# A change to a kernel

A Trainium2 kernel in Tile for eight cores. Each change is traced through the code before it is run; then its result is given, and at the end why.

## The inputs

From the reference program:

~~~python
D_MODEL = 1024
BATCH = 1
SEQ = 1024
DEPTH = 1
CHUNK = 64
POOL_GROUPS = 4
POOL_WINDOWS = (2, 4, 8, 16)
POOL_WIDTH = D_MODEL // 2
POOL_GROUP_DIM = POOL_WIDTH // POOL_GROUPS
SB_HEAD_DIM = 64
SB_HEADS = D_MODEL // 128
SB_WIDTH = SB_HEADS * SB_HEAD_DIM
SB_BLOCK = 128
MEM_LEN = 256
X_HEADS = 4
X_HEAD_DIM = D_MODEL // 16
X_WIDTH = X_HEADS * X_HEAD_DIM
N_BRANCHES = 3
D_FF = -(-8 * D_MODEL // (3 * 256)) * 256
RMS_EPS = 1e-6
IN_WIDTH = POOL_WIDTH + 3 * SB_WIDTH + X_WIDTH + N_BRANCHES * D_MODEL
kernel_name = "hybrid_pool_stickbreak_memx_block"
_drawn_inputs = setup_float32
def setup_float32(seed: int = 0) -> dict:
    key = jax.random.key(0)
    ks = jax.random.split(key, 20)
    f32 = jnp.float32
    def nrm(k, shape, fan_in):
        return jax.random.normal(k, shape, f32) * (fan_in ** -0.5)
    def gain(k, shape):
        return 1.0 + 0.02 * jax.random.normal(k, shape, f32)
    L = DEPTH
    return {
        "x": jax.random.normal(ks[0], (BATCH, SEQ, D_MODEL), f32),
        "mem": jax.random.normal(ks[1], (BATCH, MEM_LEN, D_MODEL), f32),
        "norm_mix_pre": gain(ks[2], (L, D_MODEL)),
        "w_in": nrm(ks[3], (L, D_MODEL, IN_WIDTH), D_MODEL),
        "w_pool_mix": nrm(ks[4], (L, POOL_GROUPS, POOL_GROUP_DIM, POOL_GROUP_DIM), POOL_GROUP_DIM),
        "pool_scale": gain(ks[5], (L, POOL_WIDTH)),
        "w_pool_o": nrm(ks[6], (L, POOL_WIDTH, D_MODEL), POOL_WIDTH),
        "w_sb_o": nrm(ks[7], (L, SB_WIDTH, D_MODEL), SB_WIDTH),
        "norm_mem": gain(ks[8], (L, D_MODEL)),
        "w_mem_kv": nrm(ks[9], (L, D_MODEL, 2 * X_WIDTH), D_MODEL),
        "w_x_o": nrm(ks[10], (L, X_WIDTH, D_MODEL), X_WIDTH),
        "w_out": nrm(ks[11], (L, D_MODEL, D_MODEL), D_MODEL),
        "norm_mix_post": gain(ks[12], (L, D_MODEL)),
        "norm_ffn_pre": gain(ks[13], (L, D_MODEL)),
        "w_ffn_in": nrm(ks[14], (L, D_MODEL, 2 * D_FF), D_MODEL),
        "w_ffn_out": nrm(ks[15], (L, D_FF, D_MODEL), D_FF),
        "norm_ffn_post": gain(ks[16], (L, D_MODEL)),
    }
def setup_float32(seed=0):
    import zlib
    import numpy as np
    out = dict(_drawn_inputs(seed))
    spreads = {}
    factors = {'norm_mix_pre': 2.971,
     'pool_scale': 11.564,
     'norm_mem': 8.0,
     'norm_mix_post': 3.515,
     'norm_ffn_pre': 3.311,
     'norm_ffn_post': 17.547}
    for name, (base, spread) in spreads.items():
        noise = np.random.default_rng([zlib.crc32(name.encode()), seed]).standard_normal(out[name].shape)
        drawn = base * np.exp(spread * noise) if base else spread * noise
        out[name] = __import__('jax').numpy.asarray(drawn.astype(out[name].dtype))
    for name, factor in factors.items():
        out[name] = (out[name] * factor).astype(out[name].dtype)
    return out
def setup_inputs():
    return {k: jnp.asarray(v).astype(jnp.bfloat16) for k, v in setup_float32(0).items()}
~~~

## The kernel

This version passes the check below.

~~~python
from contextlib import ExitStack
from concourse import mybir, bass
BF = mybir.dt.bfloat16
F32 = mybir.dt.float32
FR = mybir.dt.float32r
A = mybir.ActivationFunctionType
OP = mybir.AluOpType
AX = mybir.AxisListType
G8 = [list(range(8))]
EPS = 1e-6
DFF = 2816
FO = 352
FT = ((0, 128), (128, 128), (256, 96))
def input_shard_spec():
    return {}
def kernel(tc, ins, outs):
    nc = tc.nc
    pid = nc.partition_id()
    x_d, mem_d = ins["x"][0], ins["mem"][0]
    w_in, w_mkv = ins["w_in"][0], ins["w_mem_kv"][0]
    w_fi, w_fo = ins["w_ffn_in"][0], ins["w_ffn_out"][0]
    with ExitStack() as es:
        P = es.enter_context(tc.sbuf_pool(name="p", bufs=1))
        W = es.enter_context(tc.sbuf_pool(name="w", bufs=2))
        PS = es.enter_context(tc.psum_pool(name="ps", bufs=2))
        def bank(name, tag, bufs, shape=(128, 512), dt=F32):
            return PS.tile(list(shape), dt, name=name, tag=tag, bufs=bufs)
        def mm_bank(shape=(128, 512), dt=F32):
            return bank("mm", "mm", 2, shape, dt)
        def z_bank(shape=(128, 512), dt=F32):
            return bank("z", "z", 4, shape, dt)
        def acc_bank(shape=(128, 512), dt=F32):
            return bank("acc", "acc", 2, shape, dt)
        def kview(ap):
            return ap.rearrange("(k p) n -> p k n", p=128)
        ld = nc.sync.dma_start
        x_all = P.tile([128, 8, 1024], BF, name="x_all", tag="xa")
        early = P.tile([128, 8192], BF, name="early", tag="e16")
        def eview(i, n, pat, **kw):
            return early[:, i:i + n].rearrange(pat, **kw)
        wqk = eview(0, 1024, "p (k n) -> p k n", k=8)
        wvp = eview(1024, 1024, "p (k n) -> p k n", k=8)
        nT = eview(2048, 1024, "p (k w f) -> p k w f", k=8, w=2)
        xp = eview(3072, 1024, "p (h m) -> p h m", h=4)
        xpT = eview(4096, 1024, "p (h m) -> p h m", h=8)
        wmT = eview(5120, 512, "p (g m) -> p g m", g=4)
        wps = eview(5632, 512, "p (g m) -> p g m", g=4)
        wpo = eview(6144, 512, "p (g m) -> p g m", g=4)
        wmix = eview(6656, 512, "p (g m) -> p g m", g=4)
        gcol = P.tile([128, 8], BF, name="gcol")
        def ldx(t):
            ld(out=x_all[:, t, :], in_=x_d[t * 128:(t + 1) * 128, :])
        ldx(0)
        ldx(1)
        nc.scalar.dma_start(out=gcol[:], in_=ins["norm_mix_pre"][0].rearrange("(k p) -> p k", p=128))
        ldx(2)
        ldx(3)
        for j in range(2):
            ld(out=wqk[:, :, j * 64:(j + 1) * 64], in_=kview(w_in[:, bass.ds(512 + j * 512 + pid * 64, 64)]))
        ldx(4)
        ldx(5)
        ld(out=wvp[:, :, 0:64], in_=kview(w_in[:, bass.ds(1536 + pid * 64, 64)]))
        ld(out=wvp[:, :, 64:128], in_=kview(w_in[:, bass.ds(pid * 64, 64)]))
        ldx(6)
        ldx(7)
        memb = P.tile([128, 2, 2, 1024], BF, name="memb", tag="t2")
        mem_t, mn = memb[:, 0], memb[:, 1]
        ld(out=mem_t, in_=mem_d.rearrange("(t p) d -> p t d", p=128))
        gmem = P.tile([128, 8], BF, name="gmem")
        ld(out=gmem[:], in_=ins["norm_mem"][0].rearrange("(k p) -> p k", p=128))
        wt1 = P.tile([128, 8, 768], BF, name="wt1", tag="t1")
        wmkv, wxq = wt1[:, :, 0:512], wt1[:, :, 512:768]
        ld(out=wmkv, in_=kview(w_mkv))
        wg = P.tile([128, 8, 3, 128], BF, name="wg")
        for b in range(3):
            ld(out=wg[:, :, b, :], in_=kview(w_in[:, bass.ds(2304 + b * 1024 + pid * 128, 128)]))
        ld(out=wxq, in_=kview(w_in[:, 2048:2304]))
        ld(out=wmix[:], in_=ins["w_pool_mix"][0].rearrange("g c d -> c g d"))
        pscol = P.tile([128, 4], BF, name="pscol")
        ld(out=pscol[:], in_=ins["pool_scale"][0].rearrange("(k p) -> p k", p=128))
        ld(out=wpo[:], in_=kview(ins["w_pool_o"][0][:, bass.ds(pid * 128, 128)]))
        wxo = P.tile([128, 2, 128], BF, name="wxo")
        ld(out=wxo[:], in_=kview(ins["w_x_o"][0][:, bass.ds(pid * 128, 128)]))
        wsb = P.tile([128, 4, 128], BF, name="wsb")
        for r in range(8):
            ld(out=wsb[r * 16:(r + 1) * 16, :, :], in_=ins["w_sb_o"][0][r * 64:(r + 1) * 64, bass.ds(pid * 128, 128)].rearrange("(c p) n -> p c n", p=16))
        g2col = P.tile([128, 8], BF, name="g2col")
        ld(out=g2col[:], in_=ins["norm_ffn_pre"][0].rearrange("(k p) -> p k", p=128))
        gpost = P.tile([128, 512], BF, name="gpost")
        gfin = P.tile([128, 512], BF, name="gfin")
        xres = [P.tile([128, 512], BF, name=f"xres{w}") for w in range(2)]
        for h in range(2):
            hp, hc = slice(h * 64, h * 64 + 64), slice(h * 512, h * 512 + 512)
            ld(out=gpost[hp, :], in_=ins["norm_mix_post"][0][hc].unsqueeze(0).broadcast_to([64, 512]))
            ld(out=gfin[hp, :], in_=ins["norm_ffn_post"][0][hc].unsqueeze(0).broadcast_to([64, 512]))
            for w in range(2):
                ld(out=xres[w][hp, :], in_=x_d[bass.ds(w * 512 + pid * 64, 64), hc])
        dummy = P.tile([128, 1], F32, name="dummy")
        nc.gpsimd.memset(dummy[:], 0.5)
        dout = P.tile([128, 1], F32, name="dout")
        nc.scalar.activation(dout[:], dummy[:], A.Softplus)
        idf = P.tile([128, 128], F32, name="idf")
        nc.gpsimd.memset(idf[:], 1.0)
        nc.gpsimd.affine_select(out=idf[:], in_=idf[:], pattern=[[1, 128]], compare_op=OP.is_equal, fill=0.0, base=0, channel_multiplier=-1)
        idb = P.tile([128, 128], BF, name="idb")
        nc.vector.tensor_copy(idb[:], idf[:])
        onesf = P.tile([128, 128], F32, name="onesf")
        nc.gpsimd.memset(onesf[:], 1.0)
        onesr = P.tile([128, 128], FR, name="onesr")
        nc.vector.tensor_copy(onesr[:], onesf[:])
        nonesr = P.tile([128, 128], FR, name="nonesr")
        nc.vector.tensor_scalar_mul(nonesr[:], onesf[:], -1.0)
        trif = P.tile([128, 128], F32, name="trif")
        nc.gpsimd.memset(trif[:], -1.0)
        nc.gpsimd.affine_select(out=trif[:], in_=trif[:], pattern=[[-1, 128]], compare_op=OP.is_ge, fill=0.0, base=0, channel_multiplier=1)
        ntri = P.tile([128, 128], FR, name="ntri")
        nc.vector.tensor_copy(ntri[:], trif[:])
        maskneg = P.tile([128, 128], BF, name="maskneg")
        nc.gpsimd.memset(maskneg[:], 0.0)
        nc.gpsimd.affine_select(out=maskneg[:], in_=maskneg[:], pattern=[[1, 128]], compare_op=OP.is_gt, fill=-1e30, base=0, channel_multiplier=-1)
        pair = P.tile([128, 128], F32, name="pair")
        nc.vector.tensor_scalar_mul(pair[:], idf[:], 1.0 / 1024)
        nc.vector.tensor_scalar_mul(pair[:, 0:64], idf[:, 0:64], 1.0 / 1024)
        pairx = P.tile([128, 128], F32, name="pairx")
        nc.gpsimd.memset(pairx[:], 0.0)
        for b0 in (64, -64):
            nc.gpsimd.affine_select(out=pairx[:], in_=pairx[:], pattern=[[1, 128]], compare_op=OP.not_equal, fill=1.0 / 1024, base=b0, channel_multiplier=-1)
        nc.vector.tensor_tensor(pair[:], pair[:], pairx[:], OP.add)
        nhalf = P.tile([128, 8], F32, name="nhalf")
        nc.gpsimd.memset(nhalf[:], -0.5)
        wtab = P.tile([128, 8], F32, name="wtab")
        for r in range(8):
            nc.gpsimd.memset(wtab[:, r:r + 1], float(2 << (r // 2)))
        wcol = P.tile([128, 2], F32, name="wcol")
        nc.vector.tensor_copy(wcol[:, 0:1], wtab[:, bass.ds(pid, 1)])
        nc.vector.reciprocal(wcol[:, 1:2], wcol[:, 0:1])
        dif = P.tile([128, 128], F32, name="dif")
        nc.gpsimd.iota(dif[:], pattern=[[1, 128]], base=0, channel_multiplier=-1, allow_small_or_imprecise_dtypes=True)
        tp1 = P.tile([128, 128], F32, name="tp1")
        nc.gpsimd.iota(tp1[:], pattern=[[1, 128]], base=1, channel_multiplier=0, allow_small_or_imprecise_dtypes=True)
        pm = P.tile([128, 128], F32, name="pm")
        nc.vector.tensor_scalar(pm[:], dif[:], wcol[:, 0:1], None, OP.is_lt)
        nc.vector.scalar_tensor_tensor(pm[:], dif[:], 0.0, pm[:], OP.is_ge, OP.mult)
        pmain = P.tile([128, 128], FR, name="pmain")
        nc.vector.scalar_tensor_tensor(pmain[:], pm[:], wcol[:, 1:2], idf[:], OP.mult, OP.subtract)
        nc.vector.tensor_scalar(tp1[:], tp1[:], wcol[:, 0:1], None, OP.min)
        nc.vector.reciprocal(tp1[:], tp1[:])
        nc.vector.tensor_tensor(tp1[:], pm[:], tp1[:], OP.mult)
        pfirst = P.tile([128, 128], FR, name="pfirst")
        nc.vector.tensor_tensor(pfirst[:], tp1[:], idf[:], OP.subtract)
        nc.vector.tensor_scalar(pm[:, 0:16], dif[:, 0:16], 128.0, wcol[:, 0:1], OP.add, OP.is_lt)
        pprev = P.tile([128, 16], FR, name="pprev")
        nc.vector.tensor_scalar(pprev[:], pm[:, 0:16], wcol[:, 1:2], None, OP.mult)
        xT = P.tile([128, 8, 1024], BF, name="xT", tag="xT")
        rbc = P.tile([128, 1024], F32, name="rbc")
        r_col = P.tile([128, 8], F32, name="r_col")
        ss = P.tile([128, 8], F32, name="ss")
        def stat(t, eng):
            junk = W.tile([128, 1024], BF, name="junk" + eng, bufs=1)
            if eng == "a":
                nc.scalar.activation(junk[:], x_all[:, t, :], A.Square, accum_out=ss[:, t:t + 1])
            else:
                nc.vector.scalar_tensor_tensor(junk[:], x_all[:, t, :], 1.0, x_all[:, t, :], OP.mult, OP.mult, accum_out=ss[:, t:t + 1])
        tps = {}
        def trans(w, t):
            if t == 0:
                tps[w] = [z_bank((128, 2, 512), BF) for _ in range(4)]
            for k in range(8):
                nc.tensor.transpose(tps[w][k // 2][:, k % 2, t * 128:(t + 1) * 128], x_all[:, w * 4 + t, k * 128:(k + 1) * 128], idb[:])
        def evac(w):
            for k in range(8):
                o = xT[:, k, w * 512:(w + 1) * 512]
                i = tps[w][k // 2][:, k % 2, :]
                if k % 8 in (1, 4, 6):
                    nc.scalar.activation(o, i, A.Copy, scale=gcolf[:, k:k + 1])
                else:
                    nc.vector.tensor_scalar_mul(o, i, gcolf[:, k:k + 1])
        def rstd_w(w):
            s4 = slice(w * 4, w * 4 + 4)
            nc.gpsimd.tensor_scalar(r_col[:, s4], ss[:, s4], 1.0 / 1024, EPS, OP.mult, OP.add)
            nc.gpsimd.tensor_tensor(r_col[:, s4], r_col[:, s4], nhalf[:, 0:4], OP.pow)
            rps = acc_bank()
            for t in range(4):
                dg = W.tile([128, 128], FR, name="dg")
                nc.vector.tensor_scalar_mul(dg[:], idf[:], r_col[:, w * 4 + t:w * 4 + t + 1])
                nc.tensor.matmul(rps[:, t * 128:(t + 1) * 128], lhsT=onesr[:], rhs=dg[:], start=True, stop=True)
            nc.vector.tensor_copy(rbc[:, w * 512:(w + 1) * 512], rps[:])
        qT = P.tile([64, 1024], FR, name="qT", tag="k0")
        kT = P.tile([64, 1024], FR, name="kT", tag="k1")
        V = P.tile([128, 8, 64], BF, name="V")
        pin = P.tile([128, 8, 64], FR, name="pin")
        ws = [slice(0, 512), slice(512, 1024)]
        def qk_mm(w):
            qk = mm_bank()
            for k in range(8):
                nc.tensor.matmul(qk[:], lhsT=wqk[:, k, :], rhs=xT[:, k, ws[w]], start=(k == 0), stop=(k == 7))
            return qk
        def qk_ev(w, qk):
            nc.vector.scalar_tensor_tensor(qT[:, ws[w]], qk[0:64, :], 0.125, rbc[0:64, ws[w]], OP.mult, OP.mult)
            nc.vector.tensor_tensor(kT[:, ws[w]], qk[64:128, :], rbc[64:128, ws[w]], OP.mult)
        def vp(w):
            vps = mm_bank((128, 4, 128))
            for t in range(4):
                for k in range(8):
                    nc.tensor.matmul(vps[:, t, :], lhsT=xT[:, k, w * 512 + t * 128:w * 512 + (t + 1) * 128], rhs=wvp[:, k, :], start=(k == 0), stop=(k == 7))
            rb = r_col[:, w * 4:w * 4 + 4].unsqueeze(2).broadcast_to([128, 4, 64])
            nc.vector.tensor_tensor(V[:, w * 4:w * 4 + 4, :], vps[:, :, 0:64], rb, OP.mult)
            nc.vector.tensor_tensor(pin[:, w * 4:w * 4 + 4, :], vps[:, :, 64:128], rb, OP.mult)
        gcolf = P.tile([128, 8], F32, name="gcolf")
        nc.vector.tensor_copy(gcolf[:], gcol[:])
        stat(0, "a")
        stat(1, "v")
        for t in range(4):
            trans(0, t)
        evac(0)
        stat(2, "a")
        stat(3, "v")
        trans(1, 0)
        trans(1, 1)
        qkA = qk_mm(0)
        rstd_w(0)
        qk_ev(0, qkA)
        stat(4, "a")
        trans(1, 2)
        trans(1, 3)
        vp(0)
        evac(1)
        stat(5, "v")
        stat(6, "a")
        stat(7, "v")
        wo = P.tile([128, 8, 1024], BF, name="wo", tag="xa")
        for kk in range(2):
            ld(out=wo[:, 4 * kk:4 * kk + 4, :], in_=kview(ins["w_out"][0][kk * 512:(kk + 1) * 512, :]))
        def z_into(ps, j, i):
            off = max(0, i * 128 - j * 512)
            nc.tensor.matmul(ps[:, off:512], lhsT=kT[:, i * 128:(i + 1) * 128], rhs=qT[:, j * 512 + off:(j + 1) * 512], start=True, stop=True)
            if i >= 4 * j:
                nc.tensor.matmul(ps[:, off:off + 128], lhsT=idb[:], rhs=maskneg[:], start=False, stop=True, skip_group_check=True)
            return off
        sp = {}
        sp_all = P.tile([128, 4608], FR, name="sp_all", tag="sp")
        spo = [0]
        def phase1(j, i):
            zp = z_bank()
            off = z_into(zp, j, i)
            s = sp_all[:, spo[0]:spo[0] + 512 - off]
            spo[0] += 512 - off
            nc.scalar.activation(s, zp[:, off:], A.Softplus)
            sp[j, i] = s
        oT = [P.tile([64, 512], BF, name=f"oT{j}") for j in range(2)]
        S = {}
        ops = {}
        def phase2_pre(j, i):
            top = 4 * j + 3
            pp = z_bank()
            off = z_into(pp, j, i)
            if i < top:
                nc.tensor.matmul(pp[:, off:], lhsT=nonesr[:], rhs=S[j][:, off:], start=False, stop=True, skip_group_check=True)
            nc.tensor.matmul(pp[:, off:], lhsT=ntri[:], rhs=sp[j, i], start=False, stop=True, skip_group_check=True)
            at = W.tile([128, 512], BF, name="at", bufs=3)
            nc.scalar.activation(at[:, off:], pp[:, off:], A.Exp)
            if i > 0:
                cur = P.tile([128, 512], FR, name=f"S{j}{i}", tag="S", bufs=2)
                noff = max(0, (i - 1) * 128 - j * 512)
                if noff < off:
                    nc.vector.memset(cur[:, noff:off].bitcast(F32), 0.0)
                if i == top:
                    nc.vector.tensor_copy(cur[:, off:], sp[j, i])
                else:
                    nc.vector.tensor_tensor(cur[:, off:], S[j][:, off:], sp[j, i], OP.add)
                S[j] = cur
            return at, off
        def phase2_av(j, i, at, off):
            top = 4 * j + 3
            if i == top:
                ops[j] = acc_bank((64, 512))
            nc.tensor.matmul(ops[j][:, off:], lhsT=V[:, i, :], rhs=at[:, off:], start=(i == top), stop=True, skip_group_check=True)
            if i == 0:
                nc.vector.tensor_copy(oT[j][:], ops[j][:])
        def gather(outp, inp, **kw):
            with tc.collective(replica_groups=G8, shared_outs=[outp], sems=1) as cc:
                (rs,) = cc.sems
                cc.remote_dma_broadcast_einops(outp, inp, remote_sem=rs, **kw)
                cc.wait_inc(rs, 16, acquire=[outp])
        mss = P.tile([128, 2], F32, name="mss")
        memT = P.tile([128, 8, 256], BF, name="memT", tag="k2")
        mr = P.tile([128, 2], F32, name="mr")
        mkT = P.tile([128, 2, 256], BF, name="mkT")
        mv = P.tile([128, 2, 256], BF, name="mv")
        def mem_stat():
            for t in range(2):
                junk = W.tile([128, 1024], BF, name="junkv", bufs=1)
                nc.vector.scalar_tensor_tensor(junk[:], mem_t[:, t, :], 1.0, mem_t[:, t, :], OP.mult, OP.mult, accum_out=mss[:, t:t + 1])
            nc.gpsimd.tensor_scalar(mr[:], mss[:], 1.0 / 1024, EPS, OP.mult, OP.add)
            nc.gpsimd.tensor_tensor(mr[:], mr[:], nhalf[:, 0:2], OP.pow)
            for t in range(2):
                nc.vector.tensor_scalar_mul(mn[:, t, :], mem_t[:, t, :], mr[:, t:t + 1])
        def mem_trans(t):
            tp = mm_bank((128, 8, 128), BF)
            for k in range(8):
                nc.tensor.transpose(tp[:, k, :], mn[:, t, k * 128:(k + 1) * 128], idb[:])
            nc.vector.tensor_tensor(memT[:, :, t * 128:(t + 1) * 128], tp[:], gmem[:].unsqueeze(2).broadcast_to([128, 8, 128]), OP.mult)
        def mem_k():
            ps = mm_bank((128, 2, 256))
            for c in range(2):
                for k in range(8):
                    nc.tensor.matmul(ps[:, c, :], lhsT=wmkv[:, k, c * 128:(c + 1) * 128], rhs=memT[:, k, :], start=(k == 0), stop=(k == 7))
            nc.vector.tensor_scalar_mul(mkT[:], ps[:], 0.125)
        def mem_v():
            ps = mm_bank((128, 2, 256))
            for c in range(2):
                for k in range(8):
                    nc.tensor.matmul(ps[:, c, :], lhsT=memT[:, k, c * 128:(c + 1) * 128], rhs=wmkv[:, k, 256:512], start=(k == 0), stop=(k == 7))
            nc.vector.tensor_copy(mv[:], ps[:])
        xqT = P.tile([128, 2, 128], BF, name="xqT")
        def own_rows():
            xv = xT[:].rearrange("p k (w f) -> p k w f", w=2)
            rv = rbc[:].rearrange("p (w f) -> p w f", w=2)
            for w in range(2):
                nc.vector.tensor_tensor(nT[:, :, w, :], xv[:, :, w, bass.ds(pid * 64, 64)], rv[:, w, bass.ds(pid * 64, 64)].unsqueeze(1).broadcast_to([128, 8, 64]), OP.mult)
        def xq():
            ps = mm_bank((128, 2, 128))
            for c in range(2):
                for k in range(8):
                    nc.tensor.matmul(ps[:, c, :], lhsT=wxq[:, k, c * 128:(c + 1) * 128], rhs=nT[:, k].rearrange("p w f -> p (w f)"), start=(k == 0), stop=(k == 7))
            nc.vector.tensor_copy(xqT[:], ps[:])
        xmax = P.tile([128, 4], F32, name="xmax")
        xsum = P.tile([128, 4], F32, name="xsum")
        xoT = P.tile([128, 2, 2, 64], BF, name="xoT")
        def x_soft(c):
            scs = []
            for e in range(2):
                sc = mm_bank((128, 256))
                ep = slice(e * 64, e * 64 + 64)
                nc.tensor.matmul(sc[:], lhsT=xqT[ep, c, :], rhs=mkT[ep, c, :], start=True, stop=True)
                scs.append(sc)
            for e in range(2):
                h = 2 * c + e
                nc.vector.reduce_max(xmax[:, h:h + 1], scs[e][:], axis=AX.X, negate=True)
                nc.scalar.activation(xp[:, h, :], scs[e][:], A.Exp, bias=xmax[:, h:h + 1], accum_out=xsum[:, h:h + 1])
        def x_tr():
            nc.vector.reciprocal(xsum[:], xsum[:])
            for h in range(4):
                nc.vector.tensor_scalar_mul(xp[:, h, :], xp[:, h, :], xsum[:, h:h + 1])
            tp = mm_bank((128, 8, 128), BF)
            for h in range(4):
                for m in range(2):
                    nc.tensor.transpose(tp[:, h * 2 + m, :], xp[:, h, m * 128:(m + 1) * 128], idb[:])
            nc.vector.tensor_copy(xpT[:], tp[:])
        xall = P.tile([128, 8, 2, 2, 64], BF, name="xall", tag="k3")
        def x_av():
            for c in range(2):
                pso = [mm_bank((128, 128)) for _ in range(2)]
                for e in range(2):
                    h = 2 * c + e
                    ep = slice(e * 64, e * 64 + 64)
                    for m in range(2):
                        nc.tensor.matmul(pso[e][ep, :], lhsT=mv[:, m, h * 64:(h + 1) * 64], rhs=xpT[:, h * 2 + m, :], start=(m == 0), stop=(m == 1))
                    nc.vector.tensor_copy(xoT[ep, :, c, :], pso[e][ep, :].rearrange("p (w f) -> p w f", w=2))
            gather(xall[:].rearrange("p r w c f -> p r (w c f)"), xoT[:].rearrange("p w c f -> p (w c f)"), repeat="R p x -> S p R x")
        mixT = P.tile([64, 1024], BF, name="mixT")
        om = P.tile([128, 2, 4, 512], BF, name="om", tag="t3")
        mixall = [om[:, 0], om[:, 0]]
        oall = [om[:, 1], om[:, 1]]
        def pool_mix(w):
            ps = mm_bank((64, 512))
            for t in range(4):
                tt = w * 4 + t
                nc.tensor.matmul(ps[:, t * 128:(t + 1) * 128], lhsT=pin[:, tt, :], rhs=(pfirst if tt == 0 else pmain)[:], start=True, stop=True)
                if tt > 0:
                    nc.tensor.matmul(ps[:, t * 128:t * 128 + 16], lhsT=pin[:, tt - 1, :], rhs=pprev[:], start=False, stop=True, skip_group_check=True)
            nc.vector.tensor_copy(mixT[:, ws[w]], ps[:])
            gather(mixall[w], mixT[:, ws[w]], repeat="R (c p) f -> S (R p) c f", sizes=dict(c=4, p=16))
        wpf = P.tile([128, 4, 128], BF, name="wpf")
        def fuse_pool():
            nc.vector.tensor_tensor(wps[:], wpo[:], pscol[:].unsqueeze(2).broadcast_to([128, 4, 128]), OP.mult)
            tp = mm_bank((128, 4, 128), BF)
            for g in range(4):
                nc.tensor.transpose(tp[:, g, :], wmix[:, g, :], idb[:])
            for g in range(4):
                nc.vector.tensor_copy(wmT[:, g].rearrange("d (c l p) -> d l c p", c=4, l=2), tp[:, g].rearrange("d (l c p) -> d l c p", l=2, c=4))
        def fuse_pool2():
            ps = mm_bank((128, 4, 128))
            for c in range(4):
                for g in range(4):
                    nc.tensor.matmul(ps[g * 32:(g + 1) * 32, c, :], lhsT=wmT[:, g, c * 32:(c + 1) * 32], rhs=wps[:, g, :], start=True, stop=True, tile_position=(0, g * 32))
            nc.vector.tensor_copy(wpf[:], ps[:])
        gpre = {}
        th = {}
        def gate(w, b):
            ps = mm_bank()
            for k in range(8):
                nc.tensor.matmul(ps[:], lhsT=wg[:, k, b, :], rhs=xT[:, k, ws[w]], start=(k == 0), stop=(k == 7))
            g = P.tile([128, 512], F32, name=f"gpre{w}{b}", tag="gpre", bufs=2)
            nc.vector.tensor_tensor(g[:], ps[:], rbc[:, ws[w]], OP.mult)
            gpre[w, b] = g
        def gate_act(w, b):
            t = P.tile([128, 512], BF, name=f"th{w}{b}", tag="th", bufs=3)
            nc.scalar.activation(t[:], gpre[w, b][:], A.Tanh, scale=0.5)
            th[w, b] = t
        mg = [P.tile([128, 512], BF, name=f"mg{w}") for w in range(2)]
        mgall = [P.tile([128, 8, 64], BF, name=f"mgall{w}") for w in range(2)]
        def branch(w, b):
            ps = mm_bank()
            if b == 0:
                for c in range(4):
                    nc.tensor.matmul(ps[:], lhsT=wpf[:, c, :], rhs=mixall[w][:, c, :], start=(c == 0), stop=(c == 3))
            elif b == 1:
                for c in range(4):
                    nc.tensor.matmul(ps[:], lhsT=wsb[:, c, :], rhs=oall[w][:, c, :], start=(c == 0), stop=(c == 3))
            else:
                for c in range(2):
                    nc.tensor.matmul(ps[:], lhsT=wxo[:, c, :], rhs=xall[:, :, w, c, :], start=(c == 0), stop=(c == 1))
            t = W.tile([128, 512], F32, name="br", bufs=3)
            nc.vector.scalar_tensor_tensor(t[:], th[w, b][:], 1.0, ps[:], OP.add, OP.mult)
            return t
        def merge(w):
            t0 = branch(w, 0)
            t2 = branch(w, 2)
            nc.vector.tensor_tensor(t0[:], t0[:], t2[:], OP.add)
            t1 = branch(w, 1)
            nc.vector.tensor_tensor(mg[w][:], t0[:], t1[:], OP.add)
            gather(mgall[w][:], mg[w][:], rearrange="R p (S f) -> S p R f", sizes=dict(S=8))
        def rstd(ss_, eps, name):
            ps = mm_bank((128, 512))
            nc.tensor.matmul(ps[:, 0:1], lhsT=pair[:], rhs=ss_[:], start=True, stop=True)
            r = W.tile([128, 1], F32, name=name)
            nc.vector.tensor_scalar(r[:], ps[:, 0:1], eps, None, OP.add)
            nc.gpsimd.tensor_tensor(r[:], r[:], nhalf[:, 0:1], OP.pow)
            return r
        hres = [P.tile([128, 512], F32, name=f"hres{w}") for w in range(2)]
        n2o = [P.tile([128, 8, 64], BF, name=f"n2o{w}") for w in range(2)]
        n2all = [None, None]
        def post_norm(ps, resid, dst, gain, eps):
            s = W.tile([128, 1], F32, name="pns")
            junk = W.tile([128, 512], BF, name="junk5", bufs=1)
            nc.scalar.activation(junk[:], ps[:], A.Square, accum_out=s[:])
            r = rstd(s, eps, "pnr")
            t = W.tile([128, 512], F32, name="pnt", bufs=1)
            nc.vector.scalar_tensor_tensor(t[:], ps[:], r[:], gain[:], OP.mult, OP.mult)
            nc.vector.tensor_tensor(dst[:], t[:], resid[:], OP.add)
        yw = {}
        def w_out(w):
            yw[w] = acc_bank()
            for k in range(8):
                for h in range(2):
                    nc.tensor.matmul(yw[w][h * 64:h * 64 + 64, :], lhsT=mgall[w][:, k, :], rhs=wo[:, k, h * 512:(h + 1) * 512], start=(k == 0), stop=(k == 7))
        def chain(w):
            post_norm(yw[w], xres[w], hres[w], gpost, 4 * EPS)
            s = W.tile([128, 1], F32, name="pns")
            junk = W.tile([128, 512], BF, name="junk5", bufs=1)
            nc.scalar.activation(junk[:], hres[w][:], A.Square, accum_out=s[:])
            r = rstd(s, EPS, "r2")
            n2 = W.tile([128, 512], BF, name="n2")
            nc.vector.tensor_scalar_mul(n2[:], hres[w][:], r[:])
            tp = mm_bank((128, 4, 2, 64), BF)
            for j in range(4):
                nc.tensor.transpose(tp[:, j].rearrange("p h r -> p (h r)"), n2[:, j * 128:(j + 1) * 128], idb[:])
            nc.vector.tensor_tensor(n2o[w][:].rearrange("p (h j) r -> p j h r", h=2), tp[:], g2col[:].rearrange("p (h j) -> p j h", h=2).unsqueeze(3).broadcast_to([128, 4, 2, 64]), OP.mult)
            n2all[w] = P.tile([128, 8, 512], BF, name=f"n2all{w}", tag=f"t{w + 2}")
            gather(n2all[w][:], n2o[w][:].rearrange("p k f -> p (k f)"), repeat="R p x -> S p R x")
        aT, aall = [], []
        def alloc_a():
            for w in range(2):
                aT.append(P.tile([128, 8, 3, 64], BF, name=f"aT{w}", tag=f"k{w}"))
                aall.append(P.tile([128, 8, 3, 64], BF, name=f"aall{w}", tag=f"k{w + 2}"))
                nc.gpsimd.memset(aT[w][96:128, :, 2, :], 0.0)
        fov = w_fo.rearrange("(r f) n -> f r n", r=8)
        wfo = [None] * 3
        wfl = []
        def load_wfi():
            t = P.tile([128, 8, 2, FO], BF, name="wfi", tag="t1")
            for u in range(2):
                ld(out=t[:, :, u, :], in_=kview(w_fi[:, bass.ds(u * DFF + pid * FO, FO)]))
            wfl.append(t)
        def load_wfo(j, tag):
            f0, fm = FT[j]
            wfo[j] = P.tile([128, 8, 1024], BF, name=f"wfo{j}", tag=tag)
            for q in range(2):
                ld(out=wfo[j][0:fm, q * 4:q * 4 + 4, :], in_=fov[f0:f0 + fm, q * 4:q * 4 + 4])
        def ffn_in(w, j):
            wfi = wfl[0]
            f0, fm = FT[j]
            ps = []
            for u in range(2):
                p = z_bank()
                for k in range(8):
                    nc.tensor.matmul(p[0:fm, :], lhsT=wfi[:, k, u, f0:f0 + fm], rhs=n2all[w][:, :, k * 64:(k + 1) * 64], start=(k == 0), stop=(k == 7))
                ps.append(p)
            sg = W.tile([128, 512], F32, name="sg")
            nc.scalar.activation(sg[0:fm, :], ps[0][0:fm, :], A.Silu)
            nc.vector.tensor_tensor(aT[w][0:fm, :, j, :], sg[0:fm, :].rearrange("p (s f) -> p s f", s=8), ps[1][0:fm, :].rearrange("p (s f) -> p s f", s=8), OP.mult)
        def ffn_send(w):
            gather(aall[w][:].rearrange("p r j f -> p r (j f)"), aT[w][:].rearrange("p s j f -> p s (j f)"), rearrange="R p S x -> S p R x")
        def ffn_out(w):
            y = acc_bank()
            n = 0
            for j, (f0, fm) in enumerate(FT):
                for r in range(8):
                    for h in range(2):
                        nc.tensor.matmul(y[h * 64:h * 64 + 64, :], lhsT=aall[w][0:fm, r, j, :], rhs=wfo[j][0:fm, r, h * 512:(h + 1) * 512], start=(n == 0), stop=(n == 23))
                    n += 1
            return y
        def final(w, y):
            res = P.tile([128, 512], BF, name=f"res{w}")
            post_norm(y, hres[w], res, gfin, EPS)
            gather(ev[:, w], res[:], repeat="R p x -> S p R x")
            for h in range(2):
                nc.sync.dma_start(out=outs[0][0][w * 512:(w + 1) * 512, h * 512:(h + 1) * 512].rearrange("(q r) n -> r q n", q=8), in_=ev[h * 64:h * 64 + 64, w])
        for i in range(3, -1, -1):
            phase1(0, i)
        qkB = qk_mm(1)
        rstd_w(1)
        qk_ev(1, qkB)
        vp(1)
        phase1(1, 7)
        phase1(1, 6)
        mem_stat()
        pool_mix(0)
        phase1(1, 5)
        mem_trans(0)
        phase1(1, 4)
        mem_trans(1)
        own_rows()
        phase1(1, 3)
        gate(0, 0)
        phase1(1, 2)
        mem_k()
        phase1(1, 1)
        mem_v()
        phase1(1, 0)
        xq()
        fuse_pool()
        fillers = {
            (0, 3): [lambda: gate(0, 1), lambda: gate_act(0, 0)],
            (0, 2): [lambda: x_soft(0)],
            (0, 1): [lambda: x_soft(1), lambda: fuse_pool2()],
            (0, 0): [lambda: gate_act(0, 1), lambda: gate(0, 2)],
        }
        queue = [(0, i) for i in range(3, -1, -1)] + [(1, i) for i in range(7, -1, -1)]
        fillers[1, 7] = [x_tr, lambda: gate_act(0, 2)]
        fillers[1, 6] = [x_av]
        fillers[1, 5] = [lambda: load_wfo(1, "e16"), load_wfi]
        fillers[1, 3] = [lambda: merge(0)]
        fillers[1, 2] = [lambda: gate(1, 0), lambda: pool_mix(1)]
        pend = None
        for (j, i) in queue:
            cur = (j, i) + phase2_pre(j, i)
            for f in fillers.get((j, i), []):
                f()
            if pend is not None:
                phase2_av(*pend)
                if pend[0:2] == (0, 0):
                    gather(oall[0], oT[0][:], repeat="R (c p) f -> S (R p) c f", sizes=dict(c=4, p=16))
            pend = cur
        w_out(0)
        phase2_av(*pend)
        gather(oall[1], oT[1][:], repeat="R (c p) f -> S (R p) c f", sizes=dict(c=4, p=16))
        load_wfo(2, "sp")
        gate_act(1, 0)
        gate(1, 1)
        gate_act(1, 1)
        chain(0)
        gate(1, 2)
        gate_act(1, 2)
        merge(1)
        load_wfo(0, "xT")
        alloc_a()
        ffn_in(0, 0)
        w_out(1)
        ev = P.tile([128, 2, 8, 512], BF, name="ev", tag="xa")
        ffn_in(0, 1)
        chain(1)
        ffn_in(0, 2)
        ffn_send(0)
        for j in range(3):
            ffn_in(1, j)
        ffn_send(1)
        y0 = ffn_out(0)
        final(0, y0)
        y1 = ffn_out(1)
        final(1, y1)
~~~

## The check

Each version is built for the chip and then run in the instruction-level simulator with its race detector on. The run must end, and the outputs must be finite and agree with the reference within bounds. A version can fail by a data race, a semaphore race, a deadlock, NaN or inf, wrong values, a read of memory that it has not written, or a refusal by the build. The simulator fills memory that was never written with NaN and refuses most reads of bytes that still belong to an earlier tile. Tile gives a tile its slot at its first write; tiles of one tag take their slots in the order in which the code first writes them, while other ready work may be reordered; a deadlock over slots is found when the kernel is built. The race detector takes semaphore waits and drains, with what follows from them, as order. Queue order serves between TensorE's matmuls and transposes, except in the row-tile case below; on another engine it does not order a compute instruction's write after an earlier compute instruction's read, whatever the distance. It also counts as data races, when nothing orders them, two engines on one PSUM bank and 32-partition quadrant, reads included; two matmuls from different row tiles of one tiling mode into one bank and quadrant; and two Pool instructions in which different Q7 cores both read or both write the same 16 partitions, the cores being counted from each operand's start partition. A wait on an engine's compute instruction covers its earlier compute instructions. Most reads of SBUF or PSUM bytes last written under another tensor's name are refused, padding included.

## Change 1, to the kernel above

~~~diff
--- before.py
+++ after.py
@@ -50,11 +50,9 @@
         gcol = P.tile([128, 8], BF, name="gcol")
         def ldx(t):
             ld(out=x_all[:, t, :], in_=x_d[t * 128:(t + 1) * 128, :])
-        ldx(0)
-        ldx(1)
+        for t in range(4):
+            ldx(t)
         nc.scalar.dma_start(out=gcol[:], in_=ins["norm_mix_pre"][0].rearrange("(k p) -> p k", p=128))
-        ldx(2)
-        ldx(3)
         for j in range(2):
             ld(out=wqk[:, :, j * 64:(j + 1) * 64], in_=kview(w_in[:, bass.ds(512 + j * 512 + pid * 64, 64)]))
         ldx(4)
@@ -95,62 +93,70 @@
             ld(out=gfin[hp, :], in_=ins["norm_ffn_post"][0][hc].unsqueeze(0).broadcast_to([64, 512]))
             for w in range(2):
                 ld(out=xres[w][hp, :], in_=x_d[bass.ds(w * 512 + pid * 64, 64), hc])
+        idf = P.tile([128, 128], F32, name="idf")
+        idb = P.tile([128, 128], BF, name="idb")
+        wmat = P.tile([128, 512], BF, name="wmat")
         dummy = P.tile([128, 1], F32, name="dummy")
-        nc.gpsimd.memset(dummy[:], 0.5)
         dout = P.tile([128, 1], F32, name="dout")
+        gcolf = P.tile([128, 8], F32, name="gcolf")
+        onesf = P.tile([128, 128], F32, name="onesf")
+        trif = P.tile([128, 128], F32, name="trif")
+        nhalf = P.tile([128, 8], F32, name="nhalf")
+        maskneg = P.tile([128, 128], BF, name="maskneg")
+        pairx = P.tile([128, 128], F32, name="pairx")
+        wtab = P.tile([128, 8], F32, name="wtab")
+        dif = P.tile([128, 128], F32, name="dif")
+        tp1 = P.tile([128, 128], F32, name="tp1")
+        onesr = P.tile([128, 128], FR, name="onesr")
+        nonesr = P.tile([128, 128], FR, name="nonesr")
+        ntri = P.tile([128, 128], FR, name="ntri")
+        pair = P.tile([128, 128], F32, name="pair")
+        wcol = P.tile([128, 2], F32, name="wcol")
+        pm = P.tile([128, 128], F32, name="pm")
+        pmain = P.tile([128, 128], FR, name="pmain")
+        pfirst = P.tile([128, 128], FR, name="pfirst")
+        pprev = P.tile([128, 16], FR, name="pprev")
+        nc.vector.memset(dummy[:], 0.5)
+        nc.vector.memset(wmat[:], 0.0)
+        nc.vector.memset(onesf[:], 1.0)
         nc.scalar.activation(dout[:], dummy[:], A.Softplus)
-        idf = P.tile([128, 128], F32, name="idf")
+        nc.gpsimd.memset(idb[:], 1.0)
+        nc.gpsimd.affine_select(out=idb[:], in_=idb[:], pattern=[[1, 128]], compare_op=OP.is_equal, fill=0.0, base=0, channel_multiplier=-1)
         nc.gpsimd.memset(idf[:], 1.0)
         nc.gpsimd.affine_select(out=idf[:], in_=idf[:], pattern=[[1, 128]], compare_op=OP.is_equal, fill=0.0, base=0, channel_multiplier=-1)
-        idb = P.tile([128, 128], BF, name="idb")
-        nc.vector.tensor_copy(idb[:], idf[:])
-        onesf = P.tile([128, 128], F32, name="onesf")
-        nc.gpsimd.memset(onesf[:], 1.0)
-        onesr = P.tile([128, 128], FR, name="onesr")
+        nc.gpsimd.memset(nhalf[:], -0.5)
         nc.vector.tensor_copy(onesr[:], onesf[:])
-        nonesr = P.tile([128, 128], FR, name="nonesr")
         nc.vector.tensor_scalar_mul(nonesr[:], onesf[:], -1.0)
-        trif = P.tile([128, 128], F32, name="trif")
         nc.gpsimd.memset(trif[:], -1.0)
         nc.gpsimd.affine_select(out=trif[:], in_=trif[:], pattern=[[-1, 128]], compare_op=OP.is_ge, fill=0.0, base=0, channel_multiplier=1)
-        ntri = P.tile([128, 128], FR, name="ntri")
-        nc.vector.tensor_copy(ntri[:], trif[:])
-        maskneg = P.tile([128, 128], BF, name="maskneg")
         nc.gpsimd.memset(maskneg[:], 0.0)
         nc.gpsimd.affine_select(out=maskneg[:], in_=maskneg[:], pattern=[[1, 128]], compare_op=OP.is_gt, fill=-1e30, base=0, channel_multiplier=-1)
-        pair = P.tile([128, 128], F32, name="pair")
-        nc.vector.tensor_scalar_mul(pair[:], idf[:], 1.0 / 1024)
-        nc.vector.tensor_scalar_mul(pair[:, 0:64], idf[:, 0:64], 1.0 / 1024)
-        pairx = P.tile([128, 128], F32, name="pairx")
         nc.gpsimd.memset(pairx[:], 0.0)
-        for b0 in (64, -64):
+        for b0 in (0, 64, -64):
             nc.gpsimd.affine_select(out=pairx[:], in_=pairx[:], pattern=[[1, 128]], compare_op=OP.not_equal, fill=1.0 / 1024, base=b0, channel_multiplier=-1)
-        nc.vector.tensor_tensor(pair[:], pair[:], pairx[:], OP.add)
-        nhalf = P.tile([128, 8], F32, name="nhalf")
-        nc.gpsimd.memset(nhalf[:], -0.5)
-        wtab = P.tile([128, 8], F32, name="wtab")
-        for r in range(8):
-            nc.gpsimd.memset(wtab[:, r:r + 1], float(2 << (r // 2)))
-        wcol = P.tile([128, 2], F32, name="wcol")
-        nc.vector.tensor_copy(wcol[:, 0:1], wtab[:, bass.ds(pid, 1)])
-        nc.vector.reciprocal(wcol[:, 1:2], wcol[:, 0:1])
-        dif = P.tile([128, 128], F32, name="dif")
+        for r in range(4):
+            nc.gpsimd.memset(wtab[:, 2 * r:2 * r + 2], float(2 << r))
         nc.gpsimd.iota(dif[:], pattern=[[1, 128]], base=0, channel_multiplier=-1, allow_small_or_imprecise_dtypes=True)
-        tp1 = P.tile([128, 128], F32, name="tp1")
         nc.gpsimd.iota(tp1[:], pattern=[[1, 128]], base=1, channel_multiplier=0, allow_small_or_imprecise_dtypes=True)
-        pm = P.tile([128, 128], F32, name="pm")
-        nc.vector.tensor_scalar(pm[:], dif[:], wcol[:, 0:1], None, OP.is_lt)
-        nc.vector.scalar_tensor_tensor(pm[:], dif[:], 0.0, pm[:], OP.is_ge, OP.mult)
-        pmain = P.tile([128, 128], FR, name="pmain")
-        nc.vector.scalar_tensor_tensor(pmain[:], pm[:], wcol[:, 1:2], idf[:], OP.mult, OP.subtract)
-        nc.vector.tensor_scalar(tp1[:], tp1[:], wcol[:, 0:1], None, OP.min)
-        nc.vector.reciprocal(tp1[:], tp1[:])
-        nc.vector.tensor_tensor(tp1[:], pm[:], tp1[:], OP.mult)
-        pfirst = P.tile([128, 128], FR, name="pfirst")
-        nc.vector.tensor_tensor(pfirst[:], tp1[:], idf[:], OP.subtract)
-        nc.vector.tensor_scalar(pm[:, 0:16], dif[:, 0:16], 128.0, wcol[:, 0:1], OP.add, OP.is_lt)
-        pprev = P.tile([128, 16], FR, name="pprev")
-        nc.vector.tensor_scalar(pprev[:], pm[:, 0:16], wcol[:, 1:2], None, OP.mult)
+        def consts2():
+            nc.vector.tensor_copy(ntri[:], trif[:])
+            nc.vector.tensor_copy(pair[:], pairx[:])
+        def consts3():
+            nc.vector.tensor_copy(wcol[:, 0:1], wtab[:, bass.ds(pid, 1)])
+            nc.vector.reciprocal(wcol[:, 1:2], wcol[:, 0:1])
+            nc.vector.tensor_scalar(pm[:], dif[:], wcol[:, 0:1], None, OP.is_lt)
+            nc.vector.scalar_tensor_tensor(pm[:], dif[:], 0.0, pm[:], OP.is_ge, OP.mult)
+            nc.vector.scalar_tensor_tensor(pmain[:], pm[:], wcol[:, 1:2], idf[:], OP.mult, OP.subtract)
+            nc.vector.tensor_scalar(tp1[:], tp1[:], wcol[:, 0:1], None, OP.min)
+            nc.vector.reciprocal(tp1[:], tp1[:])
+            nc.vector.tensor_tensor(tp1[:], pm[:], tp1[:], OP.mult)
+            nc.vector.tensor_tensor(pfirst[:], tp1[:], idf[:], OP.subtract)
+            nc.vector.tensor_scalar(pm[:, 0:16], dif[:, 0:16], 128.0, wcol[:, 0:1], OP.add, OP.is_lt)
+            nc.vector.tensor_scalar(pprev[:], pm[:, 0:16], wcol[:, 1:2], None, OP.mult)
+        def warm(n):
+            ps = mm_bank()
+            for _ in range(n):
+                nc.tensor.matmul(ps[:], lhsT=wmat[:, 0:128], rhs=wmat[:], start=True, stop=True)
         xT = P.tile([128, 8, 1024], BF, name="xT", tag="xT")
         rbc = P.tile([128, 1024], F32, name="rbc")
         r_col = P.tile([128, 8], F32, name="r_col")
@@ -206,31 +212,12 @@
             rb = r_col[:, w * 4:w * 4 + 4].unsqueeze(2).broadcast_to([128, 4, 64])
             nc.vector.tensor_tensor(V[:, w * 4:w * 4 + 4, :], vps[:, :, 0:64], rb, OP.mult)
             nc.vector.tensor_tensor(pin[:, w * 4:w * 4 + 4, :], vps[:, :, 64:128], rb, OP.mult)
-        gcolf = P.tile([128, 8], F32, name="gcolf")
-        nc.vector.tensor_copy(gcolf[:], gcol[:])
-        stat(0, "a")
-        stat(1, "v")
-        for t in range(4):
-            trans(0, t)
-        evac(0)
-        stat(2, "a")
-        stat(3, "v")
-        trans(1, 0)
-        trans(1, 1)
-        qkA = qk_mm(0)
-        rstd_w(0)
-        qk_ev(0, qkA)
-        stat(4, "a")
-        trans(1, 2)
-        trans(1, 3)
-        vp(0)
-        evac(1)
-        stat(5, "v")
-        stat(6, "a")
-        stat(7, "v")
-        wo = P.tile([128, 8, 1024], BF, name="wo", tag="xa")
-        for kk in range(2):
-            ld(out=wo[:, 4 * kk:4 * kk + 4, :], in_=kview(ins["w_out"][0][kk * 512:(kk + 1) * 512, :]))
+        wol = []
+        def load_wo():
+            t = P.tile([128, 8, 1024], BF, name="wo", tag="xa")
+            for kk in range(2):
+                ld(out=t[:, 4 * kk:4 * kk + 4, :], in_=kview(ins["w_out"][0][kk * 512:(kk + 1) * 512, :]))
+            wol.append(t)
         def z_into(ps, j, i):
             off = max(0, i * 128 - j * 512)
             nc.tensor.matmul(ps[:, off:512], lhsT=kT[:, i * 128:(i + 1) * 128], rhs=qT[:, j * 512 + off:(j + 1) * 512], start=True, stop=True)
@@ -241,7 +228,7 @@
         sp_all = P.tile([128, 4608], FR, name="sp_all", tag="sp")
         spo = [0]
         def phase1(j, i):
-            zp = z_bank()
+            zp = acc_bank() if j == 0 else z_bank()
             off = z_into(zp, j, i)
             s = sp_all[:, spo[0]:spo[0] + 512 - off]
             spo[0] += 512 - off
@@ -444,7 +431,7 @@
             yw[w] = acc_bank()
             for k in range(8):
                 for h in range(2):
-                    nc.tensor.matmul(yw[w][h * 64:h * 64 + 64, :], lhsT=mgall[w][:, k, :], rhs=wo[:, k, h * 512:(h + 1) * 512], start=(k == 0), stop=(k == 7))
+                    nc.tensor.matmul(yw[w][h * 64:h * 64 + 64, :], lhsT=mgall[w][:, k, :], rhs=wol[0][:, k, h * 512:(h + 1) * 512], start=(k == 0), stop=(k == 7))
         def chain(w):
             post_norm(yw[w], xres[w], hres[w], gpost, 4 * EPS)
             s = W.tile([128, 1], F32, name="pns")
@@ -507,76 +494,105 @@
             gather(ev[:, w], res[:], repeat="R p x -> S p R x")
             for h in range(2):
                 nc.sync.dma_start(out=outs[0][0][w * 512:(w + 1) * 512, h * 512:(h + 1) * 512].rearrange("(q r) n -> r q n", q=8), in_=ev[h * 64:h * 64 + 64, w])
-        for i in range(3, -1, -1):
-            phase1(0, i)
-        qkB = qk_mm(1)
-        rstd_w(1)
-        qk_ev(1, qkB)
-        vp(1)
-        phase1(1, 7)
-        phase1(1, 6)
-        mem_stat()
-        pool_mix(0)
-        phase1(1, 5)
-        mem_trans(0)
-        phase1(1, 4)
-        mem_trans(1)
-        own_rows()
-        phase1(1, 3)
-        gate(0, 0)
-        phase1(1, 2)
-        mem_k()
-        phase1(1, 1)
-        mem_v()
-        phase1(1, 0)
-        xq()
-        fuse_pool()
-        fillers = {
-            (0, 3): [lambda: gate(0, 1), lambda: gate_act(0, 0)],
-            (0, 2): [lambda: x_soft(0)],
-            (0, 1): [lambda: x_soft(1), lambda: fuse_pool2()],
-            (0, 0): [lambda: gate_act(0, 1), lambda: gate(0, 2)],
-        }
-        queue = [(0, i) for i in range(3, -1, -1)] + [(1, i) for i in range(7, -1, -1)]
-        fillers[1, 7] = [x_tr, lambda: gate_act(0, 2)]
-        fillers[1, 6] = [x_av]
-        fillers[1, 5] = [lambda: load_wfo(1, "e16"), load_wfi]
-        fillers[1, 3] = [lambda: merge(0)]
-        fillers[1, 2] = [lambda: gate(1, 0), lambda: pool_mix(1)]
-        pend = None
-        for (j, i) in queue:
-            cur = (j, i) + phase2_pre(j, i)
-            for f in fillers.get((j, i), []):
-                f()
-            if pend is not None:
-                phase2_av(*pend)
-                if pend[0:2] == (0, 0):
-                    gather(oall[0], oT[0][:], repeat="R (c p) f -> S (R p) c f", sizes=dict(c=4, p=16))
-            pend = cur
-        w_out(0)
-        phase2_av(*pend)
-        gather(oall[1], oT[1][:], repeat="R (c p) f -> S (R p) c f", sizes=dict(c=4, p=16))
-        load_wfo(2, "sp")
-        gate_act(1, 0)
-        gate(1, 1)
-        gate_act(1, 1)
-        chain(0)
-        gate(1, 2)
-        gate_act(1, 2)
-        merge(1)
-        load_wfo(0, "xT")
-        alloc_a()
-        ffn_in(0, 0)
-        w_out(1)
-        ev = P.tile([128, 2, 8, 512], BF, name="ev", tag="xa")
-        ffn_in(0, 1)
-        chain(1)
-        ffn_in(0, 2)
-        ffn_send(0)
-        for j in range(3):
-            ffn_in(1, j)
-        ffn_send(1)
-        y0 = ffn_out(0)
-        final(0, y0)
-        y1 = ffn_out(1)
-        final(1, y1)
+        E_ = mybir.EngineType
+        with tc.manual_schedule(engines={E_.PE, E_.DVE, E_.Activation, E_.SP}):
+            warm(8)
+            stat(0, "a")
+            stat(1, "v")
+            for t in range(4):
+                trans(0, t)
+            stat(2, "a")
+            nc.vector.tensor_copy(gcolf[:], gcol[:])
+            stat(3, "v")
+            evac(0)
+            qkA = qk_mm(0)
+            rstd_w(0)
+            qk_ev(0, qkA)
+            consts2()
+            trans(1, 0)
+            trans(1, 1)
+            stat(4, "a")
+            stat(5, "v")
+            phase1(0, 3)
+            phase1(0, 2)
+            trans(1, 2)
+            trans(1, 3)
+            stat(6, "a")
+            stat(7, "v")
+            load_wo()
+            evac(1)
+            vp(0)
+            qkB = qk_mm(1)
+            phase1(0, 1)
+            phase1(0, 0)
+            rstd_w(1)
+            qk_ev(1, qkB)
+            vp(1)
+            phase1(1, 7)
+            phase1(1, 6)
+            consts3()
+            mem_stat()
+            pool_mix(0)
+            phase1(1, 5)
+            mem_trans(0)
+            phase1(1, 4)
+            mem_trans(1)
+            own_rows()
+            phase1(1, 3)
+            gate(0, 0)
+            phase1(1, 2)
+            mem_k()
+            phase1(1, 1)
+            mem_v()
+            phase1(1, 0)
+            xq()
+            fuse_pool()
+            fillers = {
+                (0, 3): [lambda: gate(0, 1), lambda: gate_act(0, 0)],
+                (0, 2): [lambda: x_soft(0)],
+                (0, 1): [lambda: x_soft(1), lambda: fuse_pool2()],
+                (0, 0): [lambda: gate_act(0, 1), lambda: gate(0, 2)],
+            }
+            queue = [(0, i) for i in range(3, -1, -1)] + [(1, i) for i in range(7, -1, -1)]
+            fillers[1, 7] = [x_tr, lambda: gate_act(0, 2)]
+            fillers[1, 6] = [x_av]
+            fillers[1, 5] = [lambda: load_wfo(1, "e16"), load_wfi]
+            fillers[1, 3] = [lambda: merge(0)]
+            fillers[1, 2] = [lambda: gate(1, 0), lambda: pool_mix(1)]
+            pend = None
+            for (j, i) in queue:
+                cur = (j, i) + phase2_pre(j, i)
+                for f in fillers.get((j, i), []):
+                    f()
+                if pend is not None:
+                    phase2_av(*pend)
+                    if pend[0:2] == (0, 0):
+                        gather(oall[0], oT[0][:], repeat="R (c p) f -> S (R p) c f", sizes=dict(c=4, p=16))
+                pend = cur
+            w_out(0)
+            phase2_av(*pend)
+            gather(oall[1], oT[1][:], repeat="R (c p) f -> S (R p) c f", sizes=dict(c=4, p=16))
+            load_wfo(2, "sp")
+            gate_act(1, 0)
+            gate(1, 1)
+            gate_act(1, 1)
+            chain(0)
+            gate(1, 2)
+            gate_act(1, 2)
+            merge(1)
+            load_wfo(0, "xT")
+            alloc_a()
+            ffn_in(0, 0)
+            w_out(1)
+            ev = P.tile([128, 2, 8, 512], BF, name="ev", tag="xa")
+            ffn_in(0, 1)
+            chain(1)
+            ffn_in(0, 2)
+            ffn_send(0)
+            for j in range(3):
+                ffn_in(1, j)
+            ffn_send(1)
+            y0 = ffn_out(0)
+            final(0, y0)
+            y1 = ffn_out(1)
+            final(1, y1)
~~~

### Trace

1. The hunks, in order.
 - The `ldx` calls are regrouped, so `gcol`'s DMA now follows four loads.
 - Constants: tiles are declared early and `wmat` [128,512] BF is new. `dummy` and `onesf` are memset on VectorE. `idb` is built on Pool. `pairx` takes a third base, `wtab` is filled two columns at a time, and DVE work moves into `consts2`, `consts3`. `warm` is new.
 - The start-up calls are removed. `wo` (tag "xa") becomes `load_wo` with the list `wol`.
 - `phase1` takes `acc_bank()` for j=0 instead of `z_bank()`.
 - `w_out` reads `wol[0]`.
 - The body moves into `tc.manual_schedule` for PE, DVE, Activation and SP, with a new start-up order.

2. Constant values. `wtab` was `2 << (r // 2)` per column, giving 2,2,4,4,8,8,16,16. Now r=0 fills columns 0:2 with 2, r=1 fills 2:4 with 4, and r=3 fills 6:8 with 16, which is the same table. `pair` was idf/1024 plus `pairx` with ±64. Now `pairx` starts at 0 and `not_equal` fills 1/1024 where base + i - p is 0, for bases 0, 64, -64. Three disjoint diagonals give the same sum. `idb` is ones, kept where i equals p, in BF; 0 and 1 are exact there.

3. Who writes before the first read?
 - `wmat` is written by `nc.vector.memset(wmat[:], 0.0)` before `warm(8)`, all 512 columns.
 - `gcolf` is copied before `evac(0)`, its first reader on both ACT and DVE.
 - `ntri` and `pair` come from `consts2()`. Their first readers are `phase2_pre(0,3)` and `rstd` in `chain(0)`, far later.
 - `pmain`, `pfirst`, `pprev` come from `consts3()`, two calls before `pool_mix(0)`. Inside it, `pm[:, 0:16]` is overwritten only after `pmain` and `tp1` have consumed `pm`, the original order.
 - `nhalf` and `idf` are written on Pool ahead of `rstd_w(0)`.

 Each cross-engine edge is a tile dependency for which Tile makes the semaphore, and the names are unchanged.

4. Fixed order makes one question central: does any first write need a slot whose last reader stands later in the program? Tag mm has 2 slots.
 - `warm` takes slot 0 and has no reader. `qkA` takes slot 1, read in `qk_ev(0, qkA)`.
 - `vp(0)` takes slot 0 once the warm matmuls finish.
 - `qkB` takes slot 1; `qk_ev(0, qkA)` is printed earlier.
 - `vp(1)` needs `vp(0)`'s two DVE reads, which are earlier. `pool_mix(0)` needs `qk_ev(1, qkB)`, also earlier.
 - Afterwards each function reads its mm banks before returning. `x_soft` and `x_av` hold two at once, the full count and no more.

5. Tag z has 4 slots. `trans(0,0)` takes all four, and `evac(0)` is printed before `trans(1,0)`, which takes all four again. Could `phase1(0,3)`, now placed between `trans(1,1)` and `trans(1,2)`, need a z slot while `tps[1]` holds all of them? That would be a cycle: `evac(1)` waits for `trans(1,3)`, which would sit behind `phase1(0,3)` on PE. It closes on `zp = acc_bank() if j == 0 else z_bank()`. The first z use after `tps[1]` is `phase1(1,7)`, after `evac(1)`.

6. Tag acc has 2 slots, in this sequence: rps0, p(0,3), p(0,2), p(0,1), p(0,0), rps1, ops0, ops1, yw0, yw1, y0, y1.
 - p(0,2) wants rps0's slot, freed by the copy to `rbc` in `rstd_w(0)`.
 - p(0,1) wants p(0,3)'s, freed by its Softplus. rps1 wants p(0,1)'s, whose Softplus precedes it on ACT.
 - ops0 spans `phase2_av(0,3)` to `(0,0)`. yw0 is written while ops1 is open, in ops0's slot, already copied to `oT[0]`.
 - yw1 needs ops1, copied by the last `phase2_av` before `w_out(1)`. y0 needs yw0, read in `chain(0)`; y1 needs yw1, read in `chain(1)`.

 No bank is needed before its printed release.

7. The j=0 use of an acc bank: `z_into` issues start=True over off:512, then the mask matmul with start=False over off:off+128, inside columns just written. By the Trainium skill's page "PSUM — Partial Sum Buffer", the first clears the whole bank's bits and sets its own columns, so the mask adds. For i=3, off is 384 and both cover 384:512. Values hold.

8. SBUF slots. "xa": `load_wo()` waits for `x_all`'s readers. The last are `trans(1,3)`, `stat(6,"a")`, `stat(7,"v")`, all printed before it. Nothing later on SP is needed by those; their loads are issued ahead of the block. `ev` follows `w_out(1)`, wo's last reader. "e16": `load_wfo(1, ...)` runs in filler (1,5), after `x_av` at (1,6) reads `xpT`. "t1": `load_wfi` follows `xq` and `mem_v`. "sp" follows the last `phase2_pre`; "xT" follows `gate(1,2)`.

9. Rotating tiles.
 - S, 2 slots: the tile made at i reuses the one made at i+2, read by the matmul and add of `phase2_pre(j,i+1)`, already issued.
 - `at`, 3 slots: one pending plus the current tile.
 - `gpre`, 2 slots: `gate(0,2)` reuses gpre00, consumed by `gate_act(0,0)` at (0,3). `gate(1,2)` reuses gpre10, consumed by `gate_act(1,0)`.
 - `th`, 3 slots: th10 comes after `merge(0)`.
 - `dg`, 2 slots: the third waits only for the first's matmul, which stands behind `qkA` on PE with no later need.

10. PSUM collisions. In `evac`, k=0 on DVE and k=1 on ACT share a bank, and Tile serialises the pair; program order (DVE k=0, ACT k=1, then on) forms no cycle. `warm`'s bank is touched by PE alone until its release, and repeated start=True writes stay in one row tile.

11. Gathers: could fixed order leave cores waiting on each other? Every core carries the same order. Each gather's input is printed before it and its consumer after it: mgall0 at (1,3) against `w_out(0)` after the loop. `mixall[1]` overwrites `om[:,0]` at (1,2), after `merge(0)` at (1,3) has read it. The inner form of `tc.collective` and of `manual_schedule` is not printed.

12. Space: `wmat` adds 1 KiB per partition. The tiles sum to roughly 190 KiB against about 208 KiB usable, so the growth is small.

13. Weighing: no fault was found. The riskiest point is the interleaving of `phase1(0,3)` with half-done `trans(1, ·)` under a fixed PE order, and the `acc_bank() if j == 0` line closes it. What doubt remains lies in how the fixed schedule treats unprinted collective instructions. The forecast is that the version passes.

Verdict before the run: it passes the check (chance of passing: 82 in 100).

### Result

The version passed the check.

## Why change 1 passed

A near version deadlocked:

~~~text
concourse.bass_interp.DeadlockException: Deadlock detected!
Tile aT0_1062 (needed by I-1064, InstMemset from kernel.py::454) is waiting for a slot of tag 'k0' of pool 'p' (bufs=1); all of that tag's slots are held by qT_226.
Tile aT1_1065 (needed by I-1067, InstMemset from kernel.py::454) is waiting for a slot of tag 'k1' of pool 'p' (bufs=1); all of that tag's slots are held by kT_227.
Tile z_371 (needed by I-372, InstMatmult from kernel.py::223) is waiting for a slot of tag 'z' (without tag= or offset=, a tile's tag is its name) of pool 'ps' (bufs=4); all of that tag's slots are held by z_347, z_348, z_349, z_350.
[cut]
~~~

From that version to this one:

~~~diff
--- before.py
+++ after.py
@@ -229,5 +229,5 @@
         spo = [0]
         def phase1(j, i):
-            zp = z_bank()
+            zp = acc_bank() if j == 0 else z_bank()
             off = z_into(zp, j, i)
             s = sp_all[:, spo[0]:spo[0] + 512 - off]
~~~

The fragile place is `phase1(0, 3)` and `phase1(0, 2)`, set between `trans(1, 1)` and `trans(1, 2)` under `tc.manual_schedule` with PE included.

Tag z has `bufs=4`. The eight transposes of `trans(1, 0)` write all four tiles of `tps[1]`. Only `evac(1)` reads them, and it needs `trans(1, 3)`. With `zp = z_bank()`, the first matmul of `phase1(0, 3)` would wait for a z slot, while the transposes that let `evac(1)` finish stand behind it on PE. `zp = acc_bank() if j == 0 else z_bank()` takes these banks from tag acc, whose two slots are freed by work printed earlier.

The near version differs only in that line. Its message says z_371, needed by InstMatmult I-372, waits while z_347 to z_350 hold tag z. By the diff's line counts, kernel.py::223 is the first matmul of `z_into`, and only `trans` makes four z tiles in a row. Twenty numbers lie between z_350 and z_371: the 16 transposes of `trans(1, 0)` and `trans(1, 1)`, and a junk tile and an instruction for each of `stat(4, "a")` and `stat(5, "v")`. So z_371 is the bank of `phase1(0, 3)`, and z_347 to z_350 are `tps[1]`. The waits of aT0 and aT1 on qT and kT follow: the readers of qT and kT are matmuls of `z_into`, the blocked one and those behind it on PE, so these slots are never released.

The kernel before change 1 also used `z_bank()` there, but `evac(1)` stood before `phase1(0, 3)`.

The rule comes from the code and the message: under a fixed engine order, a slot must be freed by work that does not stand behind the waiting instruction. The deadlock was found at build, so nothing reached a chip.

The trace in hindsight. The forecast was right. Step 5 decided it: it named the cycle, `evac(1)` waiting for `trans(1,3)` behind `phase1(0,3)` on PE, and the line that breaks it; the near version's message fits that. Step 6 supplied the other half: recounted, the twelve acc tiles alternate over two slots and each is released by earlier printed work. Step 12's rough 190 KiB also recounts. Step 11 rested on the unprinted inner form of `tc.collective` and `manual_schedule`. The pass settles that doubt for this build and simulator run only.

To carry over. When a change fixes an engine's order and places a first write of a tag among half-finished writers of that tag, count the slots held at that point and check that their release does not depend on work behind the new write on the same engine.
